# A change to a kernel

A Trainium2 kernel in Tile for eight cores. Each change is traced through the code before it is run; then its result is given, and at the end why.

## The inputs

From the reference program:

~~~python
D_MODEL = 1024
BATCH = 1
SEQ = 256
DEPTH = 2
N_A_LAYERS = DEPTH // 2
N_B_LAYERS = DEPTH - N_A_LAYERS
PLE_DIM = 256
NORM_EPS = 1e-6
GDN_HEADS = 8
GDN_HEAD_DIM = 128
GDN_KEY_DIM = GDN_HEADS * GDN_HEAD_DIM
GDN_VALUE_DIM = GDN_HEADS * GDN_HEAD_DIM
GDN_CONV = 4
GDN_CHUNK = 64
GDN_QKV_DIM = 2 * GDN_KEY_DIM + GDN_VALUE_DIM
GDN_IN_DIM = GDN_QKV_DIM + GDN_VALUE_DIM + 2 * GDN_HEADS
SB_Q_HEADS = 16
SB_KV_HEADS = 4
SB_GROUP = SB_Q_HEADS // SB_KV_HEADS
SB_HEAD_DIM = 64
SB_BLOCK = 128
MOE_GROUPS = 4
MOE_EXPERTS_PER_GROUP = 8
MOE_N_EXPERTS = MOE_GROUPS * MOE_EXPERTS_PER_GROUP
MOE_TOP_K = 2
MOE_D_EXPERT = 256
kernel_name = "yoco_gdn_stickbreak_hmoe"
~~~

The reference program's inputs, by name, type and shape, before any split over the cores:

~~~text
x: bfloat16 [1, 256, 1024]
p: bfloat16 [2, 1, 256, 256]
attn_norm: bfloat16 [2, 1024]
moe_norm: bfloat16 [2, 1024]
ple_norm: bfloat16 [2, 1024]
gdn_w_in: bfloat16 [1, 1024, 4112]
gdn_conv: bfloat16 [1, 4, 3072]
gdn_a_log: bfloat16 [1, 8]
gdn_dt_bias: bfloat16 [1, 8]
gdn_o_norm: bfloat16 [1, 128]
gdn_w_out: bfloat16 [1, 1024, 1024]
kv_norm: bfloat16 [1024]
w_kv: bfloat16 [1024, 512]
sb_w_q: bfloat16 [1, 1024, 1024]
sb_w_out: bfloat16 [1, 1024, 1024]
moe_w_group: bfloat16 [2, 1024, 4]
moe_b_group: bfloat16 [2, 4]
moe_w_expert: bfloat16 [2, 1024, 32]
moe_b_expert: bfloat16 [2, 32]
moe_w_gate: bfloat16 [2, 4, 8, 1024, 256]
moe_w_up: bfloat16 [2, 4, 8, 1024, 256]
moe_w_down: bfloat16 [2, 4, 8, 256, 1024]
ple_w_gate: bfloat16 [2, 1024, 1024]
ple_w_proj: bfloat16 [2, 256, 1024]
final_norm: bfloat16 [1024]
~~~

## The kernel

This version passes the check below. Parts that the changes do not touch are left out, as marked.

~~~python
import math
import concourse.bass as bass
from concourse import mybir
from concourse.masks import make_identity
BF = mybir.dt.bfloat16
HF = mybir.dt.float16
F32 = mybir.dt.float32
I32 = mybir.dt.int32
AF = mybir.ActivationFunctionType
OP = mybir.AluOpType
AX = mybir.AxisListType
ET = mybir.EngineType
ALL = ("core_a", "core_b", "hbm")
GROUPS = [list(range(8))]
EPS = 1e-6
NEG = -30000.0
PAY = 130
SHIFT = 512.0
SLOTS = 32
def input_shard_spec():
    moe = (None, ("core_a", "core_b"), "hbm", None, None)
    col = (None, None, ALL)
    return {
        "moe_w_gate": moe,
        "moe_w_up": moe,
# ... lines 26 to 37 left out
def kernel(tc, ins, outs):
    nc = tc.nc
    V, S, G, T, SY = nc.vector, nc.scalar, nc.gpsimd, nc.tensor, nc.sync
# ... lines 41 to 46 left out
    ):
        o_all = [A.tile([128, 8, 128], HF, name=f"o_all{a}", tag=f"hT{a}", bufs=3) for a in range(2)]
        gd_pool = tc.sbuf_pool(name="gd", bufs=1)
        D = gd_pool.__enter__()
        def bank(dt=F32):
            n = 512 if dt == F32 else 1024
            return PS.tile([128, n], dt, name="bank", tag="bank", bufs=6)
        def acc_bank():
            return PS.tile([128, 512], F32, name="acc", tag="acc", bufs=2)
        x_sb = D.tile([128, 2, 1024], BF, name="x_sb")
# ... lines 57 to 60 left out
        sm1 = D.tile([8, 128], BF, name="sm1")
        S.dma_start(out=sm1[:], in_=ins["attn_norm"][0].rearrange("(k p) -> k p", p=128))
        w_in = D.tile([128, 4, 8, 128], BF, name="w_in")
        w_ab16 = D.tile([128, 8, 16], BF, name="w_ab16")
        S.dma_start(out=w_ab16[:], in_=wiv[:, :, 4096:4112])
        sc2 = D.tile([128, 2], BF, name="sc2")
        S.dma_start(out=sc2[:, 0:1], in_=ins["gdn_a_log"][0:1, :].broadcast_to([128, 1]))
        S.dma_start(out=sc2[:, 1:2], in_=ins["gdn_dt_bias"][0:1, :].broadcast_to([128, 1]))
        S.preload_act_table_set("natural_log_exp_and_others")
        pid = SY.partition_id()
        def load_in(s):
            SY.dma_start(out=w_in[:, s, :, :], in_=wiv[:, :, bass.ds(pid * 128 + s * 1024, 128)])
        load_in(1)
        smc = D.tile([12, 128], BF, name="smc")
# ... lines 75 to 81 left out
        def rows(ap):
            return ap.rearrange("(p k) n -> p k n", k=8)
        w_gu = [W.tile([128, 4, 8, 2, 256], BF, name=f"w_gu{l}") for l in range(2)]
        w_d = [W.tile([128, 4, 2, 1024], BF, name=f"w_d{l}") for l in range(2)]
        gu1_next = [0]
        def load_gu1(n):
            while n:
                m_, k = divmod(gu1_next[0], 8)
                j, i = divmod(m_, 2)
                w = min(n, 8 - k)
                SY.dma_start(
                    out=w_gu[1][:, j, k : k + w, i, :],
                    in_=rows(ins[("moe_w_gate", "moe_w_up")[i]][1, 0, j])[:, k : k + w, :],
                )
                gu1_next[0] += w
                n -= w
        def load_gu(l, js, parts=(0, 1)):
            for j in js:
                for i in parts:
                    SY.dma_start(
                        out=w_gu[l][:, j, :, i, :],
                        in_=rows(ins[("moe_w_gate", "moe_w_up")[i]][l, 0, j]),
                    )
        load_gu(0, (0,))
        sm2 = A.tile([4, 128], BF, name="sm2")
        SY.dma_start(out=sm2[0:2, :], in_=ins["moe_norm"][:, :])
        SY.dma_start(out=sm2[2:4, :], in_=ins["ple_norm"][:, :])
        onc = D.tile([128, 1], BF, name="onc")
        SY.dma_start(out=onc[:], in_=ins["gdn_o_norm"][0:1, :].rearrange("o p -> p o"))
        load_gu(0, (1,))
        gk = A.tile([128, 2, 8], BF, name="gk")
        SY.dma_start(out=gk[:, 0, :], in_=ins["attn_norm"][1].rearrange("(p k) -> p k", k=8))
        SY.dma_start(out=gk[:, 1, :], in_=ins["kv_norm"].rearrange("(p k) -> p k", k=8))
        wrg = [W.tile([128, 8, 4], BF, name=f"wrg{l}") for l in range(2)]
        wre = [W.tile([128, 8, 32], BF, name=f"wre{l}") for l in range(2)]
        wr = [W.tile([128, 8, 36], BF, name=f"wr{l}") for l in range(2)]
        b_r = A.tile([1, 2, 36], BF, name="b_r")
        fn_b = A.tile([128, 128], BF, name="fn_b")
        def load_router(l):
            SY.dma_start(out=wrg[l][:], in_=rows(ins["moe_w_group"][l]))
            SY.dma_start(out=wre[l][:], in_=rows(ins["moe_w_expert"][l]))
        def merge_router(l):
            V.tensor_copy(out=wr[l][:, :, 0:4], in_=wrg[l][:])
            V.tensor_copy(out=wr[l][:, :, 4:36], in_=wre[l][:])
# ... lines 126 to 129 left out
        w_go = W.tile([128, 8, 128], BF, name="w_go")
        SY.dma_start(out=w_go[:], in_=rows(ins["gdn_w_out"][0]))
        p_sb = A.tile([128, 2, 2, 256], BF, name="p_sb")
        w_pg = [W.tile([128, 8, 128], BF, name=f"w_pg{l}") for l in range(2)]
        w_pp = [W.tile([128, 2, 128], BF, name=f"w_pp{l}") for l in range(2)]
        w_q = W.tile([128, 8, 128], BF, name="w_q")
        w_kv = W.tile([128, 8, 2, 64], BF, name="w_kv")
        w_so = W.tile([128, 8, 128], BF, name="w_so")
        gate_t = A.tile([1, 16], F32, name="gate_t")
        ngate = [0]
        def gate(ap):
            i = ngate[0]
            ngate[0] += 1
            SY.dma_start(out=gate_t[0:1, i : i + 1], in_=ap)
        def load_d(l, fs):
            for f in fs:
                for j in range(4):
                    SY.dma_start(
                        out=w_d[l][:, j, f], in_=ins["moe_w_down"][l, 0, j, f * 128 : f * 128 + 128, :]
                    )
        def load_p(l):
            SY.dma_start(out=p_sb[:, l], in_=ins["p"][l, 0].rearrange("(a p) d -> p a d", p=128))
            SY.dma_start(out=w_pp[l][:], in_=ins["ple_w_proj"][l].rearrange("(k p) n -> p k n", p=128))
        def load_ple(l):
            SY.dma_start(out=w_pg[l][:], in_=rows(ins["ple_w_gate"][l]))
        def load_kv(i):
            kvv = rows(ins["w_kv"])
            pid2 = SY.snap((pid // 2) * 64)
            SY.dma_start(out=w_kv[:, :, i, :], in_=kvv[:, :, bass.ds(pid2 + 256 * i, 64)])
        load_gu(0, (3,))
        load_p(0)
        warm = A.tile([128, 512], HF, name="warm")
        V.memset(warm[:], 0.0)
        idf = A.tile([128, 128], F32, name="idf")
        make_identity(nc, idf[:])
        ones_f = A.tile([128, 128], F32, name="ones_f")
        V.memset(ones_f[:], 1.0)
        ones_h = A.tile([128, 128], HF, name="ones_h")
        V.memset(ones_h[:], 1.0)
        zeros_h = A.tile([128, 128], HF, name="zeros_h")
        V.memset(zeros_h[:], 0.0)
        idb = A.tile([128, 128], BF, name="idb")
        V.tensor_copy(out=idb[:], in_=idf[:])
        idh = A.tile([128, 128], HF, name="idh")
        V.tensor_copy(out=idh[:], in_=idf[:])
        mhalf = A.tile([128, 2], F32, name="mhalf")
        V.memset(mhalf[:], -0.5)
        half = A.tile([128, 2], F32, name="half")
        V.memset(half[:], 0.5)
        onest = A.tile([128, 1], F32, name="onest")
        V.memset(onest[:], 1.0)
        m3_up = A.tile([128, 384], HF, name="m3_up")
        m3_incl = D.tile([128, 384], HF, name="m3_incl")
        m3_out = D.tile([128, 384], HF, name="m3_out")
        m2_in = D.tile([128, 256], HF, name="m2_in")
        m_lo = D.tile([128, 128], HF, name="m_lo")
        for t in (m3_up, m3_incl, m3_out):
            V.memset(t[:, 128:256], 0.0)
        ones_b = A.tile([128, 128], BF, name="ones_b")
        V.memset(ones_b[:], 1.0)
        negones_h = A.tile([128, 128], HF, name="negones_h")
        V.memset(negones_h[:], -1.0)
        pid_v = V.partition_id()
        def select(dst, src, cmp, fill, cm, step, base=0):
            G.affine_select(
                out=dst,
                in_=src,
                pattern=[[step, 128]],
                compare_op=cmp,
                fill=fill,
                base=base,
                channel_multiplier=cm,
            )
        u_incl_f = D.tile([128, 128], F32, name="u_incl_f")
        select(u_incl_f[:], ones_f[:], OP.is_ge, 0.0, -1, 1)
        pre = {}
        for n in "qkv":
            pre[n] = D.tile([128, 259], HF, name="pre_" + n)
            G.memset(pre[n][:, 0:3], 0.0)
        bd_a = D.tile([128, 8, 16], HF, name="bd_a")
        bd_b = D.tile([128, 8, 16], HF, name="bd_b")
# ... lines 211 to 231 left out
        m_lo2 = D.tile([128, 128], HF, name="m_lo2")
        V.tensor_scalar(out=m_lo2[:], in0=m_lo[:], scalar1=NEG, scalar2=None, op0=OP.add)
        def evac(i, out_, in_):
            if i % 2 == 0:
                S.copy(out=out_, in_=in_)
            else:
                V.tensor_copy(out=out_, in_=in_)
        def dummy(n, w=512, dst=None):
            p = bank() if dst is None else dst
            for _ in range(n):
                T.matmul(p[:, 0:w], lhsT=warm[:, 0:128], rhs=warm[:, 0:w], start=True, stop=True)
        def row_bcast(dst_psum, col):
            for a in range(2):
                T.matmul(
                    dst_psum[:, a * 128 : a * 128 + 128],
                    lhsT=col[:, a : a + 1].broadcast_to([128, 128]),
                    rhs=idf[:],
                    is_transpose=True,
                    start=True,
                    stop=True,
                )
        dummy(5)
        ss0 = D.tile([128, 2], F32, name="ss0")
        junk = D.tile([128, 2, 1024], BF, name="junk")
# ... lines 256 to 264 left out
        S.activation(out=junk[:, 1], in_=x_sb[:, 1, :], func=AF.Square, accum_out=ss0[:, 1:2])
        psx = [bank(BF) for _ in range(4)]
        where = {0: (0, 0), 1: (0, 1), 2: (1, 0), 3: (1, 1), 4: (2, 0), 5: (2, 1), 6: (3, 0), 7: (3, 1)}
        ps = bank(BF)
        T.transpose(ps[:, 0:8], sm1[:], idb[0:8, 0:8])
        g0 = D.tile([128, 8], F32, name="g0")
# ... lines 271 to 277 left out
        ms0 = D.tile([128, 2], F32, name="ms0")
        rstd0 = D.tile([128, 2], F32, name="rstd0")
        xT = D.tile([128, 8, 256], HF, name="xT")
        def x_out(k):
            b_, i_ = where[k]
            src = psx[b_][:, i_ * 256 : i_ * 256 + 256]
            if b_ != 2:
                V.tensor_scalar(out=xT[:, k, :], in0=src, scalar1=g0[:, k : k + 1], scalar2=None, op0=OP.mult)
            else:
                S.activation(out=xT[:, k, :], in_=src, func=AF.Copy, scale=g0[:, k : k + 1])
        for k in (0, 1, 4, 2):
            x_out(k)
# ... lines 290 to 293 left out
        scf = D.tile([128, 2], F32, name="scf")
# ... lines 295 to 313 left out
        rrow0 = D.tile([128, 256], F32, name="rrow0")
        pj = {}
        def proj(s, ks=range(8)):
            if s not in pj:
                pj[s] = bank()
            for k in ks:
                T.matmul(pj[s][:, 0:256], lhsT=w_in[:, s, k, :], rhs=xT[:, k, :], start=k == 0, stop=k == 7)
        def proj_out(s, n):
            V.tensor_tensor(out=pre[n][:, 3:259], in0=pj[s][:, 0:256], in1=rrow0[:], op=OP.mult)
        ps = bank(BF)
        T.transpose(ps[:, 0:12], smc[:], idb[0:12, 0:12])
        gc = D.tile([128, 12], F32, name="gc")
        proj(1)
        nea = D.tile([128, 1], F32, name="nea")
        S.activation(out=nea[:], in_=scf[:, 0:1], func=AF.Exp)
        S.copy(out=rrow0[:], in_=prr[:, 0:256])
        pabv = pab[:, 0:32].rearrange("p (t i) -> p t i", i=16)
        u = D.tile([128, 2, 2], F32, name="u")
# ... lines 332 to 344 left out
        au = D.tile([128, 2], F32, name="au")
        S.activation(out=au[:], in_=u[:, 0, :], func=AF.Abs)
        S.activation(out=au[:], in_=au[:], func=AF.Exp, scale=-1.0)
        lu = D.tile([128, 2], F32, name="lu")
        S.activation(out=lu[:], in_=au[:], func=AF.Ln, bias=onest[:], scale=1.0)
        S.preload_act_table_set("exp_and_others")
        bi = D.tile([128, 2], F32, name="bi")
        S.activation(out=bi[:], in_=u[:, 1, :], func=AF.Exp)
        dg = D.tile([128, 12, 128], HF, name="dg")
        def diag(e, s, js=range(4)):
            for j in js:
                i = 4 * s + j
                e.tensor_scalar(out=dg[:, i, :], in0=idh[:], scalar1=gc[:, i : i + 1], scalar2=None, op0=OP.mult)
        def conv_fm(s, n):
            p = bank()
            for j in range(4):
                T.matmul(
                    p[:, 0:256], lhsT=dg[:, s * 4 + j, :], rhs=pre[n][:, j : j + 256], start=j == 0, stop=j == 3
                )
            return p
        def silu_th(p, name):
            th = D.tile([128, 256], F32, name=name + "_th")
            S.activation(out=th[:], in_=p[:, 0:256], func=AF.Tanh, scale=0.5)
            return th
        def silu_mul(th, p, name, dt):
            y = D.tile([128, 256], dt, name=name)
            V.scalar_tensor_tensor(out=y[:], in0=th[:], scalar=1.0, in1=p[:, 0:256], op0=OP.add, op1=OP.mult)
            return y
        diag(V, 1)
        diag(G, 2)
        proj_out(1, "k")
        sp = D.tile([128, 2], F32, name="sp")
        V.scalar_tensor_tensor(out=sp[:], in0=u[:, 0, :], scalar=0.0, in1=lu[:], op0=OP.max, op1=OP.add)
        gst = D.tile([128, 2], F32, name="gst")
# ... lines 379 to 387 left out
        cols = D.tile([128, 2, 2], F32, name="cols")
# ... lines 389 to 391 left out
        ksq = D.tile([128, 256], BF, name="ksq")
        V.tensor_copy(out=cols[:, 0, :], in_=pg[:, 0:2])
        V.tensor_scalar(out=cols[:, 1, :], in0=pg[:, 0:2], scalar1=-1.0, scalar2=None, op0=OP.mult)
        S.activation(out=ksq[:], in_=k2[:], func=AF.Square)
        V.tensor_scalar(out=bi[:], in0=bi[:], scalar1=-1.0, scalar2=-1.0, op0=OP.mult, op1=OP.add)
        def rowmat(dst, cs, masks):
            if masks is not None:
                T.matmul(dst, lhsT=idh[:], rhs=masks, start=True, stop=False)
            for i, c in enumerate(cs):
                T.matmul(
                    dst[:, i * 128 : i * 128 + 128],
                    lhsT=c.broadcast_to([128, 128]),
                    rhs=idf[:],
                    is_transpose=True,
                    start=False,
                    stop=i == len(cs) - 1,
                )
# ... lines 409 to 414 left out
        e_in = D.tile([128, 2, 128], F32, name="e_in")
# ... lines 416 to 419 left out
        e_out = D.tile([128, 384], F32, name="e_out")
# ... lines 421 to 425 left out
        s2 = D.tile([128, 2], F32, name="s2")
# ... lines 427 to 429 left out
        kn = D.tile([128, 2], F32, name="kn")
        V.tensor_scalar(out=kn[:], in0=psk[:, 0:2], scalar1=4 * EPS, scalar2=None, op0=OP.add)
        V.reciprocal(out=s2[:], in_=s2[:])
        kq = D.tile([128, 2], F32, name="kq")
        G.tensor_tensor(out=kq[:], in0=kn[:], in1=half[:], op=OP.pow)
        B = D.tile([128, 2, 2, 128], HF, name="B")
        T1 = D.tile([128, 2, 128], HF, name="T1")
# ... lines 437 to 449 left out
        u_strict = A.tile([128, 128], HF, name="u_strict")
        u_rank = A.tile([128, 128], HF, name="u_rank")
        select(u_strict[:], ones_h[:], OP.is_gt, 0.0, -1, 1)
        nl_incl = A.tile([128, 128], HF, name="nl_incl")
        select(nl_incl[:], negones_h[:], OP.is_ge, 0.0, 1, -1)
        iota_s = A.tile([128, 8, SLOTS], F32, name="iota_s")
# ... lines 456 to 462 left out
        B2 = D.tile([128, 2, 2, 128], HF, name="B2")
# ... lines 464 to 469 left out
        S.activation(out=e_out[:, 0:128], in_=pe_o[:, 0:128], func=AF.Exp, bias=cols[:, 0, 0:1])
        S.activation(out=e_out[:, 128:384], in_=pe_o[:, 128:384], func=AF.Exp, bias=cols[:, 0, 1:2])
        rs = D.tile([128, 2], F32, name="rs")
        V.scalar_tensor_tensor(out=rs[:], in0=kq[:], scalar=-0.5, in1=s2[:], op0=OP.mult, op1=OP.mult)
        B4 = D.tile([128, 2, 3, 128], HF, name="B4")
# ... lines 475 to 485 left out
        def conv_v(a):
            for j in range(4):
                T.matmul(
                    pv[:, a * 128 : a * 128 + 128],
                    lhsT=pre["v"][:, a * 128 + j : a * 128 + j + 128],
                    rhs=dg[:, 8 + j, :],
                    start=j == 0,
                    stop=j == 3,
                )
        C = D.tile([128, 2, 128], HF, name="C")
        YR = D.tile([128, 3, 128], HF, name="YR")
        eo = [e_out[:, i * 128 : i * 128 + 128] for i in range(3)]
        pgi = [pgk[:, i * 128 : i * 128 + 128] for i in range(3)]
        def l_out(dst, i):
            b = int(i > 0)
            V.scalar_tensor_tensor(
                out=dst, in0=pgi[i], scalar=s2[:, b : b + 1], in1=eo[i], op0=OP.mult, op1=OP.mult
            )
        l_out(C[:, 0], 0)
        l_out(C[:, 1], 2)
        B8 = D.tile([128, 2, 2, 128], HF, name="B8")
# ... lines 507 to 516 left out
        pvr = D.tile([128, 256], F32, name="pvr")
        for a in range(2):
            S.activation(
                out=pvr[:, a * 128 : a * 128 + 128],
                in_=pv[:, a * 128 : a * 128 + 128],
                func=AF.Copy,
                scale=rs[:, a : a + 1],
            )
        proj(0, range(2, 4))
        pe_a = bank()
        ea = D.tile([128, 384], F32, name="ea")
# ... lines 528 to 536 left out
        TT = D.tile([128, 2, 128], HF, name="TT")
# ... lines 538 to 545 left out
        E1 = D.tile([128, 2, 2, 128], HF, name="E1")
        Y1 = D.tile([128, 384], HF, name="Y1")
        p1 = [bank() for _ in range(2)]
        py = bank()
        for b in range(2):
            T.matmul(p1[b][:, 0:128], lhsT=TT[:, b], rhs=C[:, b], start=True, stop=True)
            T.matmul(p1[b][:, 128:256], lhsT=C[:, b], rhs=TT[:, b], start=True, stop=True)
            evac(b, E1[:, b].rearrange("p i c -> p (i c)"), p1[b][:, 0:256])
        ysl = [slice(0, 128), slice(128, 384)]
        T.matmul(py[:, ysl[0]], lhsT=TT[:, 0], rhs=YR[:, 0], start=True, stop=True)
        T.matmul(
            py[:, ysl[1]], lhsT=TT[:, 1], rhs=YR[:, 1:3].rearrange("p i c -> p (i c)"), start=True, stop=True
        )
        S.copy(out=Y1[:], in_=py[:, 0:384])
        def apply(py, e, y):
            for b in range(2):
                T.matmul(py[:, ysl[b]], lhsT=idh[:], rhs=y[:, ysl[b]], start=True, stop=False)
                T.matmul(py[:, ysl[b]], lhsT=e[b], rhs=y[:, ysl[b]], start=False, stop=True)
        pz_ = acc_bank()
        def z_half(a):
            for k in range(8):
                T.matmul(
                    pz_[:, a * 128 : a * 128 + 128],
                    lhsT=xT[:, k, a * 128 : a * 128 + 128],
                    rhs=w_in[:, 3, k, :],
                    start=k == 0,
                    stop=k == 7,
                )
        E2 = D.tile([128, 2, 2, 128], HF, name="E2")
        Y2 = D.tile([128, 384], HF, name="Y2")
        S.activation(out=ea[:, 0:256], in_=pe_a[:, 0:256], func=AF.Exp, bias=cols[:, 1, 0:1])
        S.activation(out=ea[:, 256:384], in_=pe_a[:, 256:384], func=AF.Exp, bias=cols[:, 1, 1:2])
        p1 = [bank() for _ in range(2)]
        py = bank()
        pq = pj[0][:, 256:512]
        for j in range(4):
# ... lines 582 to 586 left out
        q_th = silu_th(pq, "q2")
        apply(py, [E1[:, b, 1] for b in range(2)], Y1)
        S.copy(out=Y2[:], in_=py[:, 0:384])
        z_half(0)
        r0h = D.tile([128, 2], F32, name="r0h")
        V.tensor_scalar(out=r0h[:], in0=rstd0[:], scalar1=0.5, scalar2=None, op0=OP.mult)
        ms4 = D.tile([128, 2], F32, name="ms4")
        V.tensor_scalar(out=ms4[:], in0=ms0[:], scalar1=4.0, scalar2=None, op0=OP.mult)
        q2 = silu_mul(q_th, pq, "q2", HF)
        E4 = D.tile([128, 2, 128], HF, name="E4")
        Y3 = D.tile([128, 384], HF, name="Y3")
        p1 = bank()
        py = bank()
        for b in range(2):
            T.matmul(p1[:, b * 128 : b * 128 + 128], lhsT=E2[:, b, 0], rhs=E2[:, b, 1], start=True, stop=True)
        z_half(1)
        V.tensor_copy(out=E4[:].rearrange("p b c -> p (b c)"), in_=p1[:, 0:256])
        zth = D.tile([128, 256], F32, name="zth")
        for a in range(2):
            sl = slice(a * 128, a * 128 + 128)
            S.activation(out=zth[:, sl], in_=pz_[:, sl], func=AF.Tanh, scale=r0h[:, a : a + 1])
        apply(py, [E2[:, b, 1] for b in range(2)], Y2)
        S.copy(out=Y3[:], in_=py[:, 0:384])
        pgq = bank()
        T.matmul(pgq[:, 0:256], lhsT=k2[:, 0:128], rhs=q2[:], start=True, stop=True)
        T.matmul(pgq[:, 256:384], lhsT=k2[:, 128:256], rhs=q2[:, 128:256], start=True, stop=True)
        qsq = D.tile([128, 256], BF, name="qsq")
        S.activation(out=qsq[:], in_=q2[:], func=AF.Square, scale=math.sqrt(128 * EPS))
        at = D.tile([128, 384], HF, name="at")
        V.tensor_tensor(out=at[:], in0=pgq[:, 0:384], in1=ea[:], op=OP.mult)
        zg = D.tile([128, 256], F32, name="zg")
        S.preload_act_table_set("natural_log_exp_and_others")
        X = D.tile([128, 384], HF, name="X")
        py = bank()
        apply(py, [E4[:, b] for b in range(2)], Y3)
        V.tensor_copy(out=X[:], in_=py[:, 0:384])
        V.scalar_tensor_tensor(out=zg[:], in0=zth[:], scalar=1.0, in1=pz_[:, 0:256], op0=OP.add, op1=OP.mult)
        pqe = bank()
# ... lines 625 to 628 left out
        qe = D.tile([128, 2], F32, name="qe")
# ... lines 630 to 635 left out
        MT = D.tile([128, 128], HF, name="MT")
# ... lines 637 to 641 left out
        so = D.tile([128, 2], F32, name="so")
        ro = D.tile([128, 2], F32, name="ro")
        on = D.tile([128, 256], HF, name="on")
        o_pay = [A.tile([128, 128], HF, name=f"o_pay{a}") for a in range(2)]
        pot = [bank(HF) for _ in range(2)]
        def out_sq(a):
            S.activation(
                out=junk[:, 0, a * 128 : a * 128 + 128],
                in_=po[a][:, 0:128],
                func=AF.Square,
                scale=math.sqrt(1.0 / 128),
                accum_out=so[:, a : a + 1],
            )
            S.activation(
                out=ro[:, a : a + 1], in_=so[:, a : a + 1], func=AF.Ln, scale=ms4[:, a : a + 1], bias=qe[:, a : a + 1]
            )
            S.activation(out=ro[:, a : a + 1], in_=ro[:, a : a + 1], func=AF.Exp, scale=-0.5)
        onf = D.tile([128, 1], F32, name="onf")
        V.tensor_copy(out=onf[:], in_=onc[:])
# ... lines 661 to 663 left out
        for a in range(2):
# ... lines 665 to 669 left out
            if a == 0:
                S.activation(out=o_pay[a][:], in_=pot[a][:, 0:128], func=AF.Copy, scale=onf[:])
            else:
                V.tensor_scalar(out=o_pay[a][:], in0=pot[a][:, 0:128], scalar1=onf[:], scalar2=None, op0=OP.mult)
        x_c = A.tile([128, 2, 128], BF, name="x_c")
# ... lines 675 to 677 left out
        L = late_pool.__enter__()
        SAME = "R p f -> S p R f"
        ROWS = "R (q i) f -> S (R q) i f"
        links = {}
        link = []
        def whole(d):
            return d if isinstance(d, bass.AP) else d[:]
        def open_link(dsts):
            cm = tc.collective(replica_groups=GROUPS, shared_outs=[whole(d) for d in dsts], sems=len(dsts))
            cc = cm.__enter__()
            link.append((cm, cc))
            for d, sem in zip(dsts, cc.sems):
                links[id(d)] = sem
        def close_link():
            link.pop()[0].__exit__(None, None, None)
        def exchange(moves):
            cc = link[0][1]
            incs = []
            for d, s_, kind, pat in moves:
                sem = links[id(d)]
                incs.append(
                    cc.remote_dma_broadcast_einops(
                        whole(d), s_[:], remote_sem=sem, sizes={"i": 8} if pat == ROWS else None, **{kind: pat}
                    )
                )
            for (d, _, _, _), inc in zip(moves, incs):
                cc.wait_inc(links[id(d)], inc, acquire=[whole(d)])
        def allgather(moves):
            exchange([(d, s_, "repeat", pat) for d, s_, pat in moves])
        def alltoall(dst, src):
            exchange([(dst, src, "rearrange", "R p S f -> S p R f")])
        hTs, sTs = {}, {}
        def share_bufs(*names):
            res = []
            for n in names:
                hTs[n] = [A.tile([128, 8, 128], HF, name=f"{n}hT{a}", tag=f"hT{a}", bufs=3) for a in range(2)]
                sTs[n] = [A.tile([128, 8, 1], F32, name=f"{n}sT{a}", tag=f"sT{a}", bufs=3) for a in range(2)]
                res += hTs[n] + sTs[n]
            return res
        def accs_bank():
            return [acc_bank() for _ in range(2)]
        def share_h(accs, gain, name, kfac, loads, during):
            pay = [A.tile([128, 128], HF, name=f"{name}pay{a}", tag=f"sh_pay{a}", bufs=2) for a in range(2)]
            spay = [A.tile([128, 1], F32, name=f"{name}spay{a}", tag=f"sh_spay{a}", bufs=2) for a in range(2)]
            sq = A.tile([128, 256], BF, name=name + "sq", tag="sh_sq", bufs=2)
# ... lines 723 to 745 left out
            hl = A.tile([128, 2, 256], HF, name=name + "hl", tag="hl", bufs=2)
# ... lines 747 to 752 left out
            for a in range(2):
                ss = A.tile([128, 1], F32, name=f"{name}ss{a}", tag=f"sh_ss{a}", bufs=2)
                V.tensor_reduce(out=ss[:], in_=sT[a][:].rearrange("p r t -> p t r"), axis=AX.X, op=OP.add)
                r.append(A.tile([128, 1], F32, name=f"{name}r{a}", tag=f"sh_r{a}", bufs=2))
                G.tensor_tensor(out=r[a][:], in0=ss[:], in1=mhalf[:, 0:1], op=OP.pow)
            return hT, hl, r
        def residual(accs, hl, which=(0, 1)):
            for a in which:
                for i in range(2):
                    T.matmul(
                        accs[a][:, 0:128],
                        lhsT=idh[:],
                        rhs=hl[:, i, a * 128 : a * 128 + 128],
                        start=i == 0,
                        stop=False,
                    )
        esel = A.tile([32, 32, SLOTS], HF, name="esel")
        gk8 = A.tile([128, 8], BF, name="gk8")
        smT = A.tile([128, 4], F32, name="smT")
        slot = A.tile([128, 1], F32, name="slot")
        b_row = A.tile([128, 2, 36], F32, name="b_row")
        w_q2 = W.tile([128, 8, 128], HF, name="w_q2")
        w_k2 = W.tile([128, 8, 2, 64], HF, name="w_k2")
        w_v2 = W.tile([128, 8, 64], HF, name="w_v2")
        def prep():
# ... lines 778 to 790 left out
            V.tensor_scalar(out=gk8[:], in0=gk[:, 0], scalar1=0.125, scalar2=None, op0=OP.mult)
            slot_i = L.tile([128, 1], I32, name="slot_i")
            G.iota(slot_i[:], [[0, 1]], base=0, channel_multiplier=1)
            V.tensor_scalar(out=slot_i[:], in0=slot_i[:], scalar1=SLOTS - 1, scalar2=None, op0=OP.bitwise_and)
            V.tensor_copy(out=slot[:], in_=slot_i[:])
            V.tensor_scalar(out=slot[:], in0=slot[:], scalar1=-SHIFT, scalar2=None, op0=OP.add)
            dummy(6)
        def fold_q():
            G.tensor_tensor(
                out=w_q2[:], in0=w_q[:], in1=gk8[:].unsqueeze(2).broadcast_to([128, 8, 128]), op=OP.mult
            )
        def fold_k():
            for i in range(2):
                G.tensor_tensor(
                    out=w_k2[:, :, i, :],
                    in0=w_kv[:, :, 0, :],
                    in1=gk[:, 1, :].unsqueeze(2).broadcast_to([128, 8, 64]),
                    op=OP.mult,
                )
        def fold_v():
            V.tensor_tensor(
                out=w_v2[:],
                in0=w_kv[:, :, 1, :],
                in1=gk[:, 1, :].unsqueeze(2).broadcast_to([128, 8, 64]),
                op=OP.mult,
            )
        def embed(l):
            ps = bank(BF)
            for kk in range(2):
                for a in range(2):
                    T.transpose(
                        ps[:, kk * 256 + a * 128 : kk * 256 + a * 128 + 128],
                        p_sb[:, l, a, kk * 128 : kk * 128 + 128],
                        idb[:],
                    )
            pT = L.tile([128, 2, 256], HF, name=f"pT{l}", tag="pT")
            S.copy(out=pT[:].rearrange("p k t -> p (k t)"), in_=ps[:, 0:512])
            return pT
        def embed_out(l, pT):
            pe = bank()
            for a in range(2):
                for kk in range(2):
                    T.matmul(
                        pe[:, a * 128 : a * 128 + 128],
                        lhsT=pT[:, kk, a * 128 : a * 128 + 128],
                        rhs=w_pp[l][:, kk, :],
                        start=kk == 0,
                        stop=kk == 1,
                    )
            e = L.tile([128, 256], HF, name=f"emb{l}", tag="emb")
            S.activation(out=e[:], in_=pe[:, 0:256], func=AF.Copy, scale=0.5)
            return e
        def moe(acc, l):
            nm_ = f"m{l}"
            def tl(shape, dt, n, bufs=1):
                return L.tile(shape, dt, name=nm_ + n, tag="mp_" + n, bufs=bufs)
            def during(hl):
                S.preload_act_table_set("exp_and_others")
                dummy(4)
            def loads():
                if l == 0:
                    load_d(0, (0,))
                    load_d(0, (1,))
                    load_ple(0)
                    load_kv(1)
                    load_gu1(11)
                else:
                    load_gu1(64 - gu1_next[0])
                    load_d(1, (0, 1))
            hT, hl, rstd = share_h(acc, smT[:, l : l + 1], nm_, 1.0, loads, during)
            pr = [bank() for _ in range(2)]
            h_tok = tl([128, 2, 8, 128], HF, "tok")
            lg = tl([128, 2, 36], F32, "lg")
            gm = tl([128, 2], F32, "gm")
            d = tl([128, 2, 4], F32, "d")
            em = tl([128, 2, 4, 8], F32, "em")
            mx = tl([128, 2, 8], F32, "mx")
            for a in range(2):
                for k in range(8):
                    T.matmul(pr[a][:, 0:36], lhsT=hT[a][:, k, 0:128], rhs=wr[l][:, k, :], start=k == 0, stop=k == 7)
                ps = bank(HF)
                for k in range(8):
                    T.transpose(ps[:, k * 128 : k * 128 + 128], hT[a][:, k, 0:128], idh[:])
                S.activation(
                    out=h_tok[:, a].rearrange("p k d -> p (k d)"), in_=ps[:, 0:1024], func=AF.Copy, scale=rstd[a][:]
                )
            def logits(a):
                V.scalar_tensor_tensor(
                    out=lg[:, a, :],
                    in0=pr[a][:, 0:36],
                    scalar=rstd[a][:],
                    in1=b_row[:, l, :],
                    op0=OP.mult,
                    op1=OP.add,
                )
            def group_max(a):
                V.tensor_reduce(out=gm[:, a : a + 1], in_=lg[:, a, 0:4], axis=AX.X, op=OP.max)
            def group_gap(a):
                V.tensor_scalar(
                    out=d[:, a, :], in0=lg[:, a, 0:4], scalar1=gm[:, a : a + 1], scalar2=None, op0=OP.subtract
                )
            def in_group(a):
                V.scalar_tensor_tensor(
                    out=em[:, a],
                    in0=d[:, a].unsqueeze(2).broadcast_to([128, 4, 8]),
                    scalar=1e30,
                    in1=lg[:, a, 4:36].rearrange("p (g e) -> p g e", e=8),
                    op0=OP.mult,
                    op1=OP.add,
                )
            def top(a):
                V.max(out=mx[:, a, :], in_=em[:, a].rearrange("p g e -> p (g e)"))
# ... lines 903 to 932 left out
            P = tl([128, 8, SLOTS], HF, "P")
# ... lines 934 to 942 left out
            OH = [tl([128, 2, 256], HF, f"OH{i}") for i in range(4)]
            def spread(b_, i):
                for r in (2 * i, 2 * i + 1):
                    T.matmul(
                        b_[:, (r % 2) * 256 : (r % 2) * 256 + 256],
                        lhsT=esel[:, 4 * r : 4 * r + 4, :].rearrange("p e s -> p (e s)"),
                        rhs=rank[:],
                        start=True,
                        stop=True,
                    )
            def one_hot(i):
                src = ph[i][:, 0:512] if staged[i] is None else staged[i][:]
                V.tensor_scalar(
                    out=OH[i][:].rearrange("p r t -> p (r t)"), in0=src, scalar1=slot[:], scalar2=None, op0=OP.is_equal
                )
            staged = [None] * 4
            def stage(i):
                staged[i] = tl([128, 512], HF, f"st{i}")
                S.copy(out=staged[i][:], in_=ph[i][:, 0:512])
# ... lines 962 to 1023 left out
            for f in range(2):
                S.activation(out=th[:, f], in_=pgu[f][:, 0:128], func=AF.Tanh, scale=0.5)
                V.scalar_tensor_tensor(
                    out=th[:, f], in0=th[:, f], scalar=1.0, in1=pgu[f][:, 0:128], op0=OP.add, op1=OP.mult
                )
                if f == 1:
                    for j in range(4):
                        for a in range(2):
                            T.matmul(
                                pws[32 * j : 32 * j + 32, 0:1],
                                lhsT=P[:, a * 4 + j, :],
                                rhs=wh[:, a, j : j + 1],
                                start=a == 0,
                                stop=a == 1,
                                tile_position=(0, 32 * j),
                            )
                    pT = embed(l)
                    T.transpose(pst[0][:, 0:128], hh[:, 0], idh[:])
                    V.tensor_copy(out=hhT[:, 0], in_=pst[0][:, 0:128])
                V.tensor_tensor(out=hh[:, f], in0=pgu[f][:, 128:256], in1=th[:, f], op=OP.mult)
            ph = accs_bank()
            for i in range(2):
                spread(ph[i], i)
            T.transpose(pst[1][:, 0:128], hh[:, 1], idh[:])
            S.copy(out=ws[:], in_=pws[:, 0:1])
            stage(0)
            stage(1)
            V.tensor_copy(out=hhT[:, 1], in_=pst[1][:, 0:128])
            yg = [tl([128, 8, 64], HF, f"yg{i}") for i in range(2)]
            py = [bank() for _ in range(4)]
            for f in range(2):
                for q in range(4):
                    h, g = divmod(q, 2)
                    for j in range(4):
                        T.matmul(
                            py[q][32 * j : 32 * j + 32, 0:256].rearrange("p (s c) -> p s c", c=64),
                            lhsT=hhT[:, f, 32 * j : 32 * j + 32],
                            rhs=w_d[l][:, j, f].rearrange("p (s c) -> p s c", c=128)[
                                :, 4 * g : 4 * g + 4, 64 * h : 64 * h + 64
                            ],
                            start=f == 0,
                            stop=f == 1,
                            tile_position=(0, 32 * j),
                        )
            ph += [bank() for _ in range(2)]
            for i in range(2, 4):
                spread(ph[i], i)
            cv = nc.values_load(cnti[0:1, 0:1], min_val=0, max_val=256)
            close_link()
            with tc.If(cv > SLOTS):
                iota_r = tl([128, 8, SLOTS], F32, "iota_r")
                V.tensor_copy(out=iota_r[:], in_=iota_s[:])
                slot_r = tl([128, 1], F32, "slot_r")
                V.tensor_copy(out=slot_r[:], in_=slot[:])
                nri = tl([1, 1], I32, "nri")
                V.tensor_scalar(out=nri[:], in0=cnti[:], scalar1=SLOTS - 1, scalar2=None, op0=OP.add)
                V.tensor_scalar(out=nri[:], in0=nri[:], scalar1=5, scalar2=None, op0=OP.arith_shift_right)
                pos = tl([128, 64], F32, "pos")
                pf = acc_bank()
                T.matmul(pf[:, 0:64], lhsT=u_rank[:], rhs=sel[:].rearrange("p a j -> p (a j)"), start=True, stop=False)
                T.matmul(pf[:, 32:64], lhsT=ones_h[:], rhs=sel[:, 0, :], start=False, stop=True)
                V.tensor_copy(out=pos[:], in_=pf[:, 0:64])
                Pr = tl([128, 8, SLOTS], HF, "Pr")
                xr = tl([128, 8, 128], HF, "xr")
                tr = tl([128, 2, 128], F32, "tr")
                hr = tl([128, 2, 128], HF, "hr")
                hrT = tl([128, 2, 128], HF, "hrT")
                wsr = tl([128, 1], F32, "wsr")
                yr = tl([128, 8, 128], HF, "yr")
                YR_ = tl([128, 8, 128], HF, "YR_")
                OHr = tl([128, 8, 256], HF, "OHr")
                nr = nc.values_load(nri[0:1, 0:1], min_val=1, max_val=8)
                with tc.For_i(1, nr, 1):
                    V.tensor_scalar(out=iota_r[:], in0=iota_r[:], scalar1=float(SLOTS), scalar2=None, op0=OP.add)
                    V.tensor_scalar(out=slot_r[:], in0=slot_r[:], scalar1=float(SLOTS), scalar2=None, op0=OP.add)
                    V.tensor_tensor(
                        out=Pr[:].rearrange("p (a j) s -> p a j s", a=2),
                        in0=pos[:]
                        .rearrange("p (a j) -> p a j", a=2)[:, :, mine]
                        .unsqueeze(3)
                        .broadcast_to([128, 2, 4, SLOTS]),
                        in1=iota_r[:].rearrange("p (a j) s -> p a j s", a=2),
                        op=OP.is_equal,
                    )
                    for q in range(4):
                        pf = acc_bank()
# ... lines 1110 to 1120 left out
                    for f in range(2):
                        pf = acc_bank()
                        for k in range(8):
                            for j in range(4):
# ... lines 1125 to 1131 left out
                                )
                        S.activation(out=tr[:, f], in_=pf[:, 0:128], func=AF.Tanh, scale=0.5)
                        V.scalar_tensor_tensor(
                            out=tr[:, f], in0=tr[:, f], scalar=1.0, in1=pf[:, 0:128], op0=OP.add, op1=OP.mult
# ... lines 1136 to 1177 left out
                        spread(pf, i)
                        V.tensor_scalar(
                            out=OHr[:, 2 * i : 2 * i + 2, :].rearrange("p r t -> p (r t)"),
                            in0=pf[:, 0:512],
                            scalar1=slot_r[:],
                            scalar2=None,
                            op0=OP.is_equal,
                        )
                    pa = accs_bank()
                    residual(pa, hl)
                    for a in range(2):
                        for r in range(8):
                            T.matmul(
                                pa[a][:, 0:128],
                                lhsT=YR_[:, r, :],
                                rhs=OHr[:, r, a * 128 : a * 128 + 128],
                                start=False,
                                stop=r == 7,
                            )
                    for a in range(2):
                        sl = slice(a * 128, a * 128 + 128)
                        V.tensor_copy(out=hl[:, 0, sl], in_=pa[a][:, 0:128])
                        V.tensor_tensor(out=hl[:, 1, sl], in0=pa[a][:, 0:128], in1=hl[:, 0, sl], op=OP.subtract)
            acc2 = accs_bank()
            residual(acc2, hl)
            YA = tl([128, 8, 128], HF, "YA")
            YAh = [YA[:, :, 0:64], YA[:, :, 64:128]]
            open_link(YAh + (share_bufs("p0", "at") + o2_all + share_bufs("m1") if l == 0 else share_bufs("p1") + f_all + f_sT))
            for q in range(4):
                h, g = divmod(q, 2)
                dst = yg[h][:, 4 * g : 4 * g + 4, :].rearrange("p s c -> p (s c)")
                if q % 2 == 0:
                    S.activation(out=dst, in_=py[q][:, 0:256], func=AF.Copy, scale=ws[:])
                else:
                    V.tensor_scalar(out=dst, in0=py[q][:, 0:256], scalar1=ws[:], scalar2=None, op0=OP.mult)
                    alltoall(YAh[h], yg[h])
            stage(2)
            stage(3)
            e = embed_out(l, pT)
            gate(yg[0][0:1, 7, 62:64].bitcast(F32))
            if l == 0:
                load_p(1)
                load_gu1(6)
            else:
                load_ple(1)
                SY.dma_start(out=fn_b[:], in_=ins["final_norm"].rearrange("(o n) -> o n", o=1).broadcast_to([128, 128]))
            for i in range(4):
                one_hot(i)
            dummy(1)
            for a in range(2):
                for r in range(8):
                    T.matmul(
                        acc2[a][:, 0:128],
                        lhsT=YA[:, r, :],
                        rhs=OH[r // 2][:, r % 2, a * 128 : a * 128 + 128],
                        start=False,
                        stop=r == 7,
                    )
            return acc2, e
        o2_all = [L.tile([128, 8, 128], HF, name=f"o2_all{a}") for a in range(2)]
        f_all = [L.tile([128, 8, 128], HF, name=f"f_all{a}") for a in range(2)]
        f_sT = [L.tile([128, 8, 1], F32, name=f"f_sT{a}") for a in range(2)]
        open_link(o_all + share_bufs("m0"))
        allgather([(o_all[a], o_pay[a], ROWS) for a in range(2)])
        gate(o_pay[0][0:1, 0:2].bitcast(F32))
        SY.dma_start(out=w_q[:], in_=rows(ins["sb_w_q"][0]))
        load_kv(0)
        load_router(1)
        prep()
        acc = accs_bank()
        for a in range(2):
            T.matmul(acc[a][:, 0:128], lhsT=x_c[:, a, :], rhs=idb[:], start=True, stop=False)
        for a in range(2):
            for k in range(8):
                T.matmul(acc[a][:, 0:128], lhsT=w_go[:, k, :], rhs=o_all[a][:, k, :], start=False, stop=k == 7)
            dummy(1, 128)
        acc, e = moe(acc, 0)
        def ple_gate(acc, l, e, middle):
            nm_ = f"p{l}"
            def loads():
                if l == 0:
                    SY.dma_start(out=w_so[:], in_=rows(ins["sb_w_out"][0]))
                    load_gu1(9)
            hT, hl, rh = share_h(acc, smT[:, 2 + l : 3 + l], nm_, 4.0, loads, lambda hl: dummy(2))
            th = L.tile([128, 256], HF, name=nm_ + "th", tag="pth")
            m = L.tile([128, 256], HF, name=nm_ + "m", tag="pm")
            pg_ = [bank() for _ in range(2)]
            def z_th(a):
                for k in range(8):
                    T.matmul(
                        pg_[a][:, 0:128], lhsT=hT[a][:, k, 0:128], rhs=w_pg[l][:, k, :], start=k == 0, stop=k == 7
                    )
                sl = slice(a * 128, a * 128 + 128)
                S.activation(out=th[:, sl], in_=pg_[a][:, 0:128], func=AF.Tanh, scale=rh[a][:])
            def half(a):
                sl = slice(a * 128, a * 128 + 128)
                V.tensor_tensor(out=m[:, sl], in0=th[:, sl], in1=e[:, sl], op=OP.mult)
            z_th(0)
            middle(hl)
            z_th(1)
            return m, hl, half
        nxt = []
        def ple0_middle(hl):
            nxt.append(accs_bank())
            residual(nxt[0], hl)
            for a in range(2):
                T.matmul(nxt[0][a][:, 0:128], lhsT=e[:, a * 128 : a * 128 + 128], rhs=idh[:], start=False, stop=False)
            fold_v()
# ... lines 1286 to 1292 left out
        def at_during(hl):
            S.preload_act_table_set("natural_log_exp_and_others")
            merge_router(1)
            for i in range(2):
                T.matmul(pz[i][:, 0:384], lhsT=idh[:], rhs=m3_up[:], start=True, stop=False)
            dummy(2)
        def at_loads():
            load_gu1(35)
# ... lines 1301 to 1305 left out
        rr = L.tile([128, 256], F32, name="rr")
        kq_ = L.tile([128, 2, 256], HF, name="kqT")
        kT, qT = kq_[:, 0], kq_[:, 1]
        vt = L.tile([128, 2, 64], HF, name="vt")
        def row(a):
            T.matmul(
                prr[a][:, 0:128], lhsT=rstd[a][:].broadcast_to([128, 128]), rhs=idf[:], is_transpose=True, start=True, stop=True
            )
        def drain(a):
            sl = slice(a * 128, a * 128 + 128)
            S.copy(out=rr[:, sl], in_=prr[a][:, 0:128])
            V.tensor_tensor(
                out=kq_[:, :, sl],
                in0=pkq[a][:, 0:256].rearrange("p (i c) -> p i c", i=2),
                in1=rr[:, sl].unsqueeze(1).broadcast_to([128, 2, 128]),
                op=OP.mult,
            )
# ... lines 1323 to 1343 left out
        for a in range(2):
            S.activation(out=vt[:, a, :], in_=pv_[:, a * 64 : a * 64 + 64], func=AF.Copy, scale=rstd[a][:])
        pr_ = [[bank() for _ in range(2)] for _ in range(2)]
        hp = [slice(64 * i, 64 * i + 64) for i in range(2)]
# ... lines 1348 to 1364 left out
        zc = [L.tile([128, 256], F32, name=f"zc{i}") for i in range(3)]
        spz = [L.tile([128, 256], HF, name=f"spz{i}") for i in range(3)]
        atn = [L.tile([128, 256], HF, name=f"atn{i}") for i in range(3)]
        o2_pay = [L.tile([128, 128], HF, name=f"o2_pay{a}") for a in range(2)]
# ... lines 1369 to 1372 left out
        def clip(u_):
            for i, src, dst in parts[u_]:
                V.tensor_scalar(out=zc[u_][:, dst], in0=pz[i][:, src], scalar1=60.0, scalar2=None, op0=OP.min)
        def expz(u_):
            S.activation(out=zc[u_][:], in_=zc[u_][:], func=AF.Exp)
        def log1p(u_):
            S.activation(out=zc[u_][:], in_=zc[u_][:], func=AF.Ln, bias=1.0, scale=1.0)
        def logits_of(u_):
            for i, src, dst in parts[u_]:
                V.tensor_tensor(out=spz[u_][:, dst], in0=pz[i][:, src], in1=zc[u_][:, dst], op=OP.max)
                p = pr_[int(u_ > 0)][i]
                n = 256 if u_ else 128
                T.matmul(p[:, 0:n], lhsT=nl_incl[:], rhs=spz[u_][:, dst], start=False, stop=u_ == 0)
                if u_:
                    T.matmul(p[:, 0:128], lhsT=negones_h[:], rhs=spz[u_][:, 128:256], start=False, stop=True)
        def weights(u_):
            for i, src, dst in parts[u_]:
                n = 256 if u_ else 128
                S.activation(out=atn[u_][:, dst], in_=pr_[int(u_ > 0)][i][:, 0:n], func=AF.Exp)
# ... lines 1392 to 1436 left out
        uu = L.tile([128, 256], F32, name="uu")
        pt = []
        def ple1_middle(hl):
            pt.append(bank())
            for a in range(2):
                sl = slice(a * 128, a * 128 + 128)
                for i in range(2):
                    T.matmul(pt[0][:, sl], lhsT=hl[:, i, sl], rhs=idh[:], start=i == 0, stop=i == 1)
            V.tensor_tensor(out=uu[:], in0=pt[0][:, 0:256], in1=e[:], op=OP.add)
        m, hl, half = ple_gate(acc, 1, e, ple1_middle)
        h6 = L.tile([128, 256], F32, name="h6")
        f_pay = [L.tile([128, 128], HF, name=f"f_pay{a}") for a in range(2)]
        f_sp = [L.tile([128, 1], F32, name=f"f_sp{a}") for a in range(2)]
        sqf = L.tile([128, 256], BF, name="sqf")
        ssp = L.tile([128, 2], F32, name="ssp")
        sls = [slice(0, 128), slice(128, 256)]
        def f_out(a):
            V.tensor_tensor(out=f_pay[a][:], in0=h6[:, sls[a]], in1=fn_b[:], op=OP.mult)
        def f_sum(a):
            V.tensor_scalar(
                out=f_sp[a][:],
                in0=ssp[:, a : a + 1],
                scalar1=1.0 / 1024,
                scalar2=EPS / 8,
                op0=OP.mult,
                op1=OP.add,
            )
        def f_sq(a):
            S.activation(out=sqf[:, sls[a]], in_=h6[:, sls[a]], func=AF.Square, accum_out=ssp[:, a : a + 1])
        def f_add(a):
            V.tensor_tensor(out=h6[:, sls[a]], in0=m[:, sls[a]], in1=uu[:, sls[a]], op=OP.add)
# ... lines 1468 to 1482 left out
        rf = L.tile([128, 2], F32, name="rf")
        fo = [L.tile([128, 8, 128], BF, name=f"fo{a}") for a in range(2)]
        def f_scale(a):
            r_ = rf[:, a : a + 1]
            V.tensor_reduce(out=r_, in_=f_sT[a][:].rearrange("p r t -> p t r"), axis=AX.X, op=OP.add)
            if a == 0:
                G.tensor_tensor(out=r_, in0=r_, in1=mhalf[:, 0:1], op=OP.pow)
            else:
                S.activation(out=r_, in_=r_, func=AF.Ln)
                S.activation(out=r_, in_=r_, func=AF.Exp, scale=-0.5)
        def f_write(a, lo, hi, on_act):
            src = f_all[a][:, lo:hi, :]
            dst = fo[a][:, lo:hi, :]
            r_ = rf[:, a : a + 1]
            if on_act:
                S.activation(out=dst, in_=src, func=AF.Copy, scale=r_)
            else:
                V.tensor_scalar(out=dst, in0=src, scalar1=r_, scalar2=None, op0=OP.mult)
            (S if on_act else SY).dma_start(
                out=out[0, a * 128 : a * 128 + 128, lo * 128 : hi * 128], in_=dst.rearrange("p r d -> p (r d)")
            )
# ... lines 1504 to 1511 left out
~~~

## The check

Each version is built for the chip and then run in the instruction-level simulator with its race detector on. The run must end, and the outputs must be finite and agree with the reference within bounds. A version can fail by a data race, a semaphore race, a deadlock, NaN or inf, wrong values, a read of memory that it has not written, or a refusal by the build. The simulator fills memory that was never written with NaN and refuses most reads of bytes that still belong to an earlier tile. Tile gives a tile its slot at its first write; tiles of one tag take their slots in the order in which the code first writes them, while other ready work may be reordered; a deadlock over slots is found when the kernel is built.

## Change 1, to the kernel above

~~~diff
--- before.py
+++ after.py
@@ -826,8 +826,7 @@
             pT = L.tile([128, 2, 256], HF, name=f"pT{l}", tag="pT")
             S.copy(out=pT[:].rearrange("p k t -> p (k t)"), in_=ps[:, 0:512])
             return pT
-        def embed_out(l, pT):
-            pe = bank()
+        def embed_out(pT, l, pe):
             for a in range(2):
                 for kk in range(2):
                     T.matmul(
@@ -837,9 +836,6 @@
                         start=kk == 0,
                         stop=kk == 1,
                     )
-            e = L.tile([128, 256], HF, name=f"emb{l}", tag="emb")
-            S.activation(out=e[:], in_=pe[:, 0:256], func=AF.Copy, scale=0.5)
-            return e
         def moe(acc, l):
             nm_ = f"m{l}"
             def tl(shape, dt, n, bufs=1):
@@ -1068,6 +1064,8 @@
             ph += [bank() for _ in range(2)]
             for i in range(2, 4):
                 spread(ph[i], i)
+            pe = py[3][:, 256:512]
+            embed_out(pT, l, pe)
             cv = nc.values_load(cnti[0:1, 0:1], min_val=0, max_val=256)
             close_link()
             with tc.If(cv > SLOTS):
@@ -1213,7 +1211,8 @@
                     alltoall(YAh[h], yg[h])
             stage(2)
             stage(3)
-            e = embed_out(l, pT)
+            e = L.tile([128, 256], HF, name=f"emb{l}", tag="emb")
+            S.activation(out=e[:], in_=pe[:, 0:256], func=AF.Copy, scale=0.5)
             gate(yg[0][0:1, 7, 62:64].bitcast(F32))
             if l == 0:
                 load_p(1)
~~~

### Trace

1. Hunks in order.
 - Hunk 1: `embed_out(pT, l, pe)` takes its destination and no longer calls `bank()`, so one "bank" tile per layer goes.
 - Hunk 2: the `emb` tile and its activation leave `embed_out`, along with the return.
 - Hunk 3: `pe = py[3][:, 256:512]` and the four matmuls now stand after `spread(ph[3], 3)`, before `values_load` and the `If`.
 - Hunk 4: `e = L.tile(...)`, same tag "emb", is created in `moe`, and `S.activation` reads `pe` after `stage(3)`.

2. Do the shapes and names fit? `bank()` in F32 is [128, 512], 2048 bytes, one bank. The `py` loop writes `py[q][32*j : 32*j+32, 0:256]`, so columns 256 to 511 are free. `pe` is an AP of [128, 256]; `pe[:, a*128 : a*128+128]` gives bank columns 256..383 and 384..511. The call `embed_out(pT, l, pe)` matches the new parameter order. `pT` was assigned in the `f == 1` branch. This fits.

3. Are the operands written by then? `pT` comes from `embed(l)`: four transposes, then `S.copy`. `w_pp[0]` comes from `load_p(0)` at the start and `w_pp[1]` from `load_p(1)` in `moe` for l=0. Both writers precede the moved matmuls in the code, and Tile puts the waits in. Operands are K=128, M=128, N=128, output F32 in PSUM, which is legal.

4. Does the new `start=True` destroy the `py[3]` sums? Flags by hand for q=3:
 - f=0, j=0..3: start, one quadrant each.
 - f=1, j=0..3: added, `stop` set.
 - `pe` a=0 kk=0: start, four quadrants; the bits of the whole bank are cleared.
 - a=0 kk=1: adds on columns 256..383.
 - a=1 kk=0: start, clears again.
 - a=1 kk=1: adds on 384..511.

 The Trainium skill's PSUM page says `first_mm` clears bits over the bank and leaves the data bytes alone. Columns 0..255 receive no later matmul, so their sums remain readable. The a=0 half is likewise complete before a=1 clears its bits. No sum is lost in this order.

5. Can that order change? The danger would be a `pe` start between f=0 and f=1 of q=3: f=1 would then overwrite f=0. `pT` may be ready before `hhT[:, 1]`, so readiness alone does not prevent it. But `pe` is a slice of the same tile `py[3]`, not a separate tile, and same-bank accesses of one tensor are tracked per bank, with two TensorE instructions kept in queue order. Matmuls complete in program order. The exception is different row tiles; `tile_position=(0, 32 * j)` has row 0 and K=128, and the `pe` matmuls also span all 128 rows. So f=1 precedes `pe`, and the question closes on the shared tile.

6. Do two engines meet in this bank? For q=3 the reader is `V.tensor_scalar(out=dst, in0=py[q][:, 0:256], ...)`; the `pe` reader is `S.activation(out=e[:], in_=pe[:, 0:256], ...)`. Same bank, same quadrants, disjoint columns. The Trainium skill's PSUM page counts even read against read as a collision, so disjoint columns do not help. Tile's bank tracking serializes any same-bank pair of different engines within a tensor, so the Scalar read waits for the Vector read. The Vector read also waits for the last `pe` matmul. Ordered on both sides.

7. Can those waits form a cycle? Scalar: q=0, q=2, `stage(2)`, `stage(3)`, `e`. Vector: q=1, q=3. Vector q=3 needs `ws` (`S.copy` earlier) and `py[3]`; `e` needs Vector q=3. Nothing before `e` needs `e`. No cycle.

8. Slots: `py` holds four, `ph[2]` and `ph[3]` two, making the six of `bufs=6`. Formerly `pe` was a seventh waiting for a freed one; now it asks for none. `py[3]` is simply released after `e` instead of after q=3. Across the `If`, all six were already live: `py` and `ph[2:4]` are read after it in both versions. The printed `If` lines use `acc_bank()`; those left out are unaffected by a count that did not rise.

9. Tag "emb": e for l=1 is first written after the ple0 readers, `half` and the matmuls with `lhsT=e[...]`, as the tile release requires. The call of `ple_gate` for l=0 is left out. The scale 0.5 and columns 0..255 of `pe` match the old arithmetic. Semaphores and collective moves are untouched.

10. Forecast: a pass is expected. The riskiest new access is the `pe` start inside the bank holding `py[3]`, closed by the code order f=1 before `embed_out` within one tile, and by the clear touching bits only. Remaining doubt lies in that queue order.

Verdict before the run: it passes the check (chance of passing: 85 in 100).

### Result

The version passed the check.

## Why change 1 passed

A near version deadlocked:

~~~text
concourse.bass_interp.DeadlockException: Deadlock detected!
Tile bank_1073 (needed by I-1074, InstMatmult from kernel.py::833) is waiting for a slot of tag 'bank' (without tag= or offset=, a tile's tag is its name) of pool 'ps' (bufs=6); all of that tag's slots are held by bank_1031, bank_1032, bank_1033, bank_1034, bank_1067, bank_1068.
If the tiles on a line above must be live at the same time, raise bufs= for their tag or give some of them another tag.
Core 0, ins I-1075, InstMatmult from kernel.py::833 deadlocked waiting for instruction I-1074, InstMatmult from kernel.py::833 to start in instruction I-1075
[cut]
~~~

From that version to this one:

~~~diff
--- before.py
+++ after.py
@@ -827,6 +827,5 @@
             S.copy(out=pT[:].rearrange("p k t -> p (k t)"), in_=ps[:, 0:512])
             return pT
-        def embed_out(pT, l):
-            pe = bank()
+        def embed_out(pT, l, pe):
             for a in range(2):
                 for kk in range(2):
@@ -838,5 +837,4 @@
                         stop=kk == 1,
                     )
-            return pe
         def moe(acc, l):
             nm_ = f"m{l}"
@@ -1067,5 +1065,6 @@
             for i in range(2, 4):
                 spread(ph[i], i)
-            pe = embed_out(pT, l)
+            pe = py[3][:, 256:512]
+            embed_out(pT, l, pe)
             cv = nc.values_load(cnti[0:1, 0:1], min_val=0, max_val=256)
             close_link()
~~~

The place where it could most easily have broken is the "bank" tag, with `bufs=6`. When `embed_out` is called, six such tiles are live: the four of `py` and the two from `ph += [bank() for _ in range(2)]`. The printed readers of all six, the `yg` evacuations, `stage(2)` and `stage(3)`, stand after `with tc.If(cv > SLOTS):`.

In the near version `embed_out` itself ran `pe = bank()` there. Its message shows the seventh tile, `bank_1073`, needed by I-1074, waiting while `bank_1031` to `bank_1034`, `bank_1067` and `bank_1068` hold every slot. By the numbering these are `py` and `ph[2:4]`: the 32 matmuls of `py` fill 1035 to 1066, and the four of `spread` fill 1069 to 1072. Their readers come behind the early matmul and the `If`, and `tc.manual_schedule()` keeps each engine's instructions and the `If` in written order, so no slot came free.

`pe = py[3][:, 256:512]` asks for no slot. The deciding rule, that a tile takes a slot at its first write and waits if all are held, is shown by the message and the code's counts.

The shared bank is sound: `py[3]` uses columns 0 to 255 and is finished in code order before `pe` starts. By the Trainium skill's PSUM page, a matmul that begins a group clears only the written bits of the bank, never its data. The Vector and Scalar reads of that bank touch one tile and are ordered. A simulator pass does not show the chip's behaviour.

The trace in hindsight. The forecast was right. Step 8 decided it: four `py` tiles and two `ph` tiles make six, and the changed `pe` takes no seventh. It did not ask what a seventh tile at that place would do; the near version's message answers that. Steps 4 to 6 closed the other risk, the shared bank. The queue-order doubt in step 10 is settled for the simulator by the pass; a chip was not run. Step 8 could speak only for the printed lines of the `If`, and step 9 leaned partly on left-out lines about "emb".

To carry over. When a PSUM producer is moved ahead of a control-flow block, count the tiles of its tag whose readers stand after that block before giving it a new tile. If it instead borrows spare columns of a live bank, check that the first group in that bank is complete before the second group's `start=True`.
